# A change to a kernel

A Trainium2 kernel in raw Bass. Each change is traced through the code before it is run; then its result is given, and at the end why.

## The inputs

From the reference program:

~~~python
D_MODEL = 1024
BATCH = 1
SEQ = 512
DEPTH = 1
HEAD_DIM = 128
HEADS_PER_GROUP = 4
DILATION_GROUPS = ((128, 1), (512, 4), (2048, 16))
N_GROUPS = 3
ATT_WIDTH = HEADS_PER_GROUP * HEAD_DIM
QKV_WIDTH = N_GROUPS * ATT_WIDTH
BAND_BLOCK = 128
LRU_WIDTH = D_MODEL
LRU_BLOCKS = 16
LRU_BLOCK_DIM = LRU_WIDTH // LRU_BLOCKS
CONV_WIDTH = 4
LRU_C = 8.0
N_BRANCHES = 2
NORM_EPS = 1e-6
NEG_INF = -1e30
SPLIT_SIZES = (QKV_WIDTH, QKV_WIDTH, QKV_WIDTH, ATT_WIDTH, LRU_WIDTH, LRU_WIDTH, N_BRANCHES * D_MODEL)
IN_WIDTH = 3 * QKV_WIDTH + ATT_WIDTH + 2 * LRU_WIDTH + N_BRANCHES * D_MODEL
DEPTH_2 = 2
GRID_W = 64
CTX_LEN = 256
D_MIX = D_MODEL
N_MIXERS = 4
GROUP_W = D_MIX // N_MIXERS
N_PARTS = 10
D_IN = N_PARTS * GROUP_W
CONV_A_K = 31
DIFF_HEADS = 4
DIFF_DQK = GROUP_W // (2 * DIFF_HEADS)
DIFF_DV = 2 * DIFF_DQK
ROPE_HALF = DIFF_DQK // 2
ROPE_BASE = 10000.0
Q_BLOCK = 128
CHUNK = 128
SG_GROUPS = 4
SG_DIM = GROUP_W // SG_GROUPS
CONV_D_K = 3
D_FF = 4 * D_MODEL
def setup_inputs(seed=0):
    out = dict(first_inputs(seed))
    for name, value in second_inputs(seed + 1).items():
        if name != "x":
            out[name + "_2"] = value
    return out
def setup_inputs(seed=0):
    import zlib
    import numpy as np
    out = dict(_drawn_inputs(seed))
    spreads = {}
    factors = {'b_mod': 3.873,
     'g_pre': 3.011,
     'conv_b': 6.335,
     'b_rg': 60.387,
     'b_ig': 48.782,
     'g_post': 3.747,
     'conv_a_b_2': 8.0,
     'ln_a_g_2': 7.551,
     'ln_a_b_2': 64.0,
     'lam_q1_2': 4.619,
     'lam_k1_2': 6.512,
     'lam_q2_2': 8.0,
     'lam_k2_2': 8.0,
     'subln_g_2': 7.421,
     'sg_ln_g_2': 8.0,
     'sg_ln_b_2': 64.0,
     'sg_b_2': 7.877,
     'norm2_g_2': 4.059}
    for name, (base, spread) in spreads.items():
        noise = np.random.default_rng([zlib.crc32(name.encode()), seed]).standard_normal(out[name].shape)
        drawn = base * np.exp(spread * noise) if base else spread * noise
        out[name] = __import__('jax').numpy.asarray(drawn.astype(out[name].dtype))
    for name, factor in factors.items():
        out[name] = (out[name] * factor).astype(out[name].dtype)
    return out
~~~

## The kernel

This version passes the check below. Parts that the changes do not touch are left out, as marked.

~~~python
import math
from contextlib import ExitStack
import numpy as np
import concourse.bass as bass
from concourse import mybir
F32 = mybir.dt.float32
F32R = mybir.dt.float32r
ACT = mybir.ActivationFunctionType
ALU = mybir.AluOpType
AX_X = mybir.AxisListType.X
P = 128
D = 1024
KT = D // P
T = 512
TC = 256
DH = 128
EPS = 1e-6
TX = T + TC
NEG = -1e30
CW = 256
WF = KT * CW
L2 = 2
GW = 256
TAPS_A = 31
FF = 4096
NFB = FF // D
XPA = TX + 60
XPD = TX + 4
CONV_STEPS = 2 * TAPS_A
QSCALE = 32 ** -0.5
W_IN_ORDER = (0, 1, 2, 3, 4, 6, 5, 8, 9, 7)
Y_ORDER = (4, 5, 6, 7, 0, 1, 2, 3)
# ... lines 33 to 40 left out
QK_AT, V_AT, G_AT = (0, 7, 14, 17), (3, 10), (6, 13)
C_L = C_WO + N_WO
N_WIN, N_WOUT, N_FF = 10, 4, 8 * NFB
# ... lines 44 to 96 left out
class Plan:
    def __init__(self, l):
        self.per = 5 if l == 0 else 4
        self.units = 4 * self.per
        self.cut = 3 * self.per
# ... lines 102 to 104 left out
    def start(self, v):
        return self.a + 3 * v if v < self.cut else self.b + 3 * (v - self.cut)
    def scores(self, v):
        return self.start(v) - 3
    def turned(self, v):
        return self.start(v) + 2
# ... lines 111 to 116 stand in the diff
    def __init__(self, nc, base):
        self.nc, self.base = nc, ceil32(base)
    def at(self, name, shape, kb, dt=F32):
        n = 4
        for s in shape[1:]:
            n *= s
        assert self.base + int(kb * 1024) + n <= self.nc.sbuf_usable_end, name
        return self.nc.alloc_sbuf_tensor_at(name, list(shape), dt, offset=self.base + int(kb * 1024))
class Chain:
    def __init__(self, eng, sem):
        self.eng, self.sem, self.n = eng, sem, 0
    def link(self, ins):
        ins.then_inc(self.sem, 1)
        self.n += 1
        self.eng.wait_ge(self.sem, self.n)
# ... lines 132 to 136 left out
class Side:
    def __init__(self, sem, name, w, st, bc, sd, rs, nt):
        self.w, self.nj = w, w // P
# ... lines 140 to 143 left out
        self.scaled, self.high, self.shifted, self.low = (
            sem(f"{name}_{x}") for x in ("scaled", "high", "shifted", "low"))
def tile(ap, i):
    return ap[:, bass.ds(i, 1), :].rearrange("p o t -> p (o t)")
def build(nc, wst, mst, cbt, vec, xrs, xin, cin, gst, cst, msk, rop, row, sgw, sgb, out):
    with ExitStack() as ctx:
        m = Map(nc, nc.sbuf_base)
        def sem(name):
            return ctx.enter_context(nc.semaphore(name))
# ... lines 153 to 162 left out
        cT = m.at("cT", [P, KT, TC], 76)
# ... lines 164 to 188 left out
        coef = [scol(16), scol(16)]
# ... lines 190 to 194 left out
        sv_sum, sv_mean, sv_sq, sv_sd, sv_rs = (scol(6) for _ in range(5))
        assert cols[0] <= 512
        banks = ctx.enter_context(nc.psum_tensor("banks", [P, 8, 512], F32))
        acc = banks[:, 0:4, :].rearrange("p (c b) t -> p c (b t)", c=2)
        aux = banks[:, 4:8, :]
        flat = banks[:].rearrange("p a b -> p (a b)")
        ctx_acc = banks[:, 1, :].rearrange("p (c t) -> p c t", c=2)
# ... lines 202 to 236 left out
        ntc = m.at("ntc", [P, 3, TC], 204.84375)
        nsq1 = m.at("nsq1", [P, KT, TC], 152)
        hch = m.at("hch", [P, KT, TC], 128, F32R)
        hcl = m.at("hcl", [P, KT, TC], 136, F32R)
        rope = m.at("rope", [P, 2, T], 90.5)
# ... lines 242 to 247 stand in the diff
        yca = m.at("yca", [P, 2, TX], 144)
        aconv = m.at("aconv", [P, 2, XPA - 30], 150.5)
# ... lines 250 to 252 left out
        svn = m.at("svn", [P, 6, GW], 156.75)
        ug = m.at("ug", [P, 2, TX], 162.75)
        cx = m.at("cx", [P, 2, XPD], 168.75)
        sqm = m.at("sqm", [P, 2, TX], 174.8125)
# ... lines 257 to 268 left out
        stack = [m.at(f"stack{b}", [P, 4, TX], 60 + 12 * b, F32R) for b in range(2)]
# ... lines 270 to 274 left out
        relu = m.at("relu", [P, 2, TX], 192)
# ... lines 276 to 287 left out
        acc_ready = [sem(f"acc_ready{c}") for c in range(2)]
        acc_free = [sem(f"acc_free{c}") for c in range(2)]
# ... lines 290 to 295 left out
        x_kept, x_again = sem("x_kept"), sem("x_again")
        stacked = [sem(f"stacked{b}") for b in range(2)]
        x_back = [sem(f"x_back{b}") for b in range(2)]
        SX = Side(sem, "x_norm", T, aux[:, 3, 0:4], aux[:, 1, 0:T], sdx, rsx, ntx)
        SC = Side(sem, "c_norm", TC, aux[:, 0, 0:2], aux[:, 2, 0:TC], sdq, rsq, ntc)
# ... lines 301 to 304 left out
        lru_ps, lru_ri, lru_ta, lru_z, lru_sq, lru_out, lru_hi, lru_lo = (
            sem(f"lru_{x}") for x in ("ps", "ri", "ta", "z", "sq", "out", "hi", "lo"))
# ... lines 307 to 311 left out
        mix_done, mxh_done, mxl_done = sem("mix_done"), sem("mxh_done"), sem("mxl_done")
        x_done, post_scaled = sem("x_done"), sem("post_scaled")
# ... lines 314 to 320 stand in the diff
            sem(f"ln_{x}") for x in ("mean", "cen", "sq", "st", "sd", "rs", "bc", "t", "fin", "gelu"))
        sv_cen, sv_squared, sv_root = (sem(f"sv_{x}") for x in ("cen", "squared", "root"))
# ... lines 323 to 333 stand in the diff
        n_mix, n_ff, c_mix, c_ff = [], [], [], []
        for l in range(L2):
            n_mix.append(Norm(SX, True))
# ... lines 337 to 412 left out
        def layer(pe, l, gemm, norm_sums, norm_spread, wait_low, weights, step):
# ... lines 414 to 416 left out
            nj = 6 if l == 0 else 4
            p = PLAN[l]
            u0 = p.u0
            def rotated(b, n):
                for c in range(2):
                    pe.wait_ge(acc_free[c], n + 1)
                for c in range(2):
                    last = pe.matmul(aux[:, 2 * b + c, :], perm, qk[b][:, c, 0:T], start=True, stop=True)
                last.then_inc(rot, 1)
            def by_token(n, s, blocks, place, at):
                wh, wl = (w.rearrange("p (k f) -> p k f", k=KT) for w in (whi[s][:], wlo[n % W_RING][:]))
                for i, b in enumerate(blocks):
                    hi, lo, o = (hxh, hxl, P * b) if b < 4 else (hch, hcl, P * (b - 4))
                    for k in range(KT):
                        at(KT * i + k)
                        pe.matmul(place(b), hi[:, k, o:o + P], wh[:, k, :], start=(k == 0), stop=False)
                        pe.matmul(place(b), lo[:, k, o:o + P], wh[:, k, :], start=False, stop=False)
                        last = pe.matmul(place(b), hi[:, k, o:o + P], wl[:, k, :], start=False, stop=(k == KT - 1))
                return last
            def scores(v):
# ... lines 437 to 443 stand in the diff
                    pe.wait_ge(q_e, u0 + v)
                if v == p.cut:
# ... lines 446 to 497 left out
            def variances():
                pe.wait_ge(m_sq, l + 1)
# ... lines 500 to 521 left out
            def fill(g):
                for v in range(p.units):
                    if g == p.scores(v):
                        scores(v)
                    if g == p.values(v):
                        values(v)
                    if g == p.turned(v):
                        turn(v)
                if g == p.mean:
                    means()
                if g == p.sums:
                    variances()
                if g == p.spread:
                    spread()
                if g == p.mix:
                    s_mixed()
# ... lines 538 to 548 stand in the diff
                elif j == 4:
                    weights(base + 4)
                    for c in range(2):
# ... lines 552 to 558 stand in the diff
                n = base + j
# ... lines 560 to 579 stand in the diff
                fill(g)
            def o_turned(c):
                pe.wait_ge(o_n, 2 * l + c + 1)
                pe.wait_ge(q_on, u0 + p.units)
# ... lines 584 to 587 left out
            gemm(base, 0, own, ready=lambda k: pe.wait_ge(y_lo, KT * l + Y_ORDER.index(k) + 1),
                 between={(0, 0): lambda: o_turned(0), (0, 2): lambda: o_turned(1)}, order=Y_ORDER)
# ... lines 590 to 593 left out
            if l == 0:
# ... lines 595 to 600 left out
                for c in range(2):
# ... lines 602 to 607 left out
                    last.then_inc(acc_ready[c], 1)
                n += 1
                weights(n)
                for k in range(KT):
                    if k == 4:
                        norm_sums(SX, n_ff[0], nsq2)
                    wait_low(SC, c_ff[0], k)
# ... lines 615 to 634 left out
            for b in range(0, NFB):
                for kind in range(2):
                    for i in range(4):
# ... lines 638 to 640 left out
                        if l == 0 and n == base + N_FF - 1:
# ... lines 642 to 647 left out
                            for c in range(2):
# ... lines 649 to 652 left out
                                last.then_inc(acc_ready[c], 1)
                            norm_spread(SX, n_mix[1])
                            continue
                        ready = None
                        if (kind, i) == (1, 0):
                            ready = lambda k: pe.wait_ge(f_lo, KT * b + (KT * NFB * l + k + 1))
                        gemm(n, i % 2, hid if kind else own, ready=ready)
        def layer_act(act, l, split, norm_square, norm_root, norm_high, mod_shift):
            base = C_L + l * N_L
            two = l == 0
            wx = TX if two else T
            nj = wx // P
            p = PLAN[l]
            u0 = p.u0
            act.wait_ge(lam_s, l + 1)
            act.activation(lam_x, lam_p, ACT.Exp).then_inc(lam_e, 1)
            def high(b):
                w = TX if two or b else T
                act.wait_ge(roped, 4 * l + 2 * b + 2)
                act.activation(qk_h[b][:, :, 0:w], qk[b][:, :, 0:w], ACT.Copy).then_inc(qk_hi, 1)
            for j, (dst, func) in enumerate(((av, ACT.Copy), (sigt, ACT.Sigmoid), (qk[0], ACT.Copy),
                                             (qk[1], ACT.Copy),
# ... lines 675 to 683 stand in the diff
                        act.activation(dst[:, c, 0:T], acc[:, c, 0:T], func)
                        ins = act.activation(dst[:, c, T:TX], acc[:, c, T:TX], func, scale=QSCALE)
                    elif j == 1 and two:
                        act.activation(dst[:, c, 0:T], acc[:, c, 0:T], func)
                        ins = act.activation(dst[:, c, T:TX], acc[:, c, TX:TX + TC], func)
# ... lines 689 to 715 stand in the diff
                    if j == 6:
                        act.wait_ge(qk_kept[1], 32 * (l + 1))
# ... lines 718 to 728 stand in the diff
            def upto(g):
                while done[0] + 8 < g and done[0] < 80:
# ... lines 731 to 750 left out
            def scaled(v):
# ... lines 752 to 758 left out
            def out(v):
# ... lines 760 to 764 left out
                act.activation(ptd[:, v % 2, 0:w], turned[:, 0:w], ACT.Copy).then_inc(q_pt, 1)
            def square_o(c):
                act.wait_ge(q_on, u0 + p.units * (c + 1) // 2)
                act.activation(osq[:, 0:nj, :], onat[:, 0:nj, c * P:(c + 1) * P], ACT.Square).then_inc(o_sq, 1)
# ... lines 769 to 773 left out
            def run(v0, v1):
                for part in range(2):
                    exp(v0, part)
                for v in range(v0, v1):
                    if v + 1 < v1:
                        exp(v + 1, 0)
                    if v > v0:
                        scaled(v - 1)
                    if v + 1 < v1:
                        exp(v + 1, 1)
                    if p.turned(v) < 80:
                        out(v)
            run(0, p.cut)
            scaled(p.cut - 1)
            act.wait_ge(acc_free[1], base + 7)
            for j in range(nj):
# ... lines 790 to 803 stand in the diff
            act.wait_ge(m_st, l + 1)
            act.activation(lnd[:, 0:nj], ps_st[:, 0:nj], ACT.Sqrt, bias=epsc, scale=1.0 / GW).then_inc(m_sd, 1)
# ... lines 806 to 816 left out
            def y_high(i):
# ... lines 818 to 822 left out
                elif k in (6, 7):
                    act.wait_ge(acc_free[1], base + N_WIN)
# ... lines 825 to 835 left out
            act.wait_ge(acc_ready[1], base + N_WIN)
# ... lines 837 to 886 left out
            def ff(b, end=False):
                for i in range(2):
                    for s in range(2):
                        n = 8 * b + (base + 2 * i + s)
                        for c in range(2):
                            t = 4 * i + 2 * s + c
                            f0 = KT * b + (KT * NFB * l + t)
                            act.wait_ge(acc_ready[c], n + 1)
                            act.wait_ge(f_sq, f0 + 1)
                            act.activation(relu[:, c, 0:wx], acc[:, c, 0:wx], ACT.Relu).then_inc(acc_free[c], 1)
# ... lines 897 to 900 left out
                            ins.then_inc(f_hi, 1)
                        split(n + 2)
                for i in range(4):
                    if end and i < 3:
# ... lines 905 to 910 stand in the diff
                ff(b, end=(b == NFB - 1))
            n = base + N_FF - 1
            if l == 0:
                for c in range(2):
                    act.wait_ge(x_free, c + 1)
                    if c:
# ... lines 917 to 925 stand in the diff
                    act.wait_ge(acc_free[c], n + 1)
                    norm_square(SX, xT, nsqf, KT - 2 + c)
                norm_root(SX, n_fin)
        def layer_dve(dve, link, l, split, norm_inverse, norm_scale, modulate, modulation, coefficients):
            base = C_L + l * N_L
            two = l == 0
            wx = TX if two else T
            nj = wx // P
# ... lines 934 to 938 left out
            dve.tensor_reduce(lam_p, scr.rearrange("p (i d) -> p i d", i=2), AX_X, ALU.add).then_inc(lam_s, 1)
            dve.wait_ge(lam_e, l + 1)
# ... lines 941 to 947 left out
            def rotate(b):
                src, scale = qk[b], (QSCALE, 1.0)[b]
                dve.wait_ge(ld_rope[l], 16)
                dve.wait_ge(rot, 2 * l + b + 1)
                for c in range(2):
# ... lines 953 to 957 left out
                    dve.tensor_tensor(src[:, c, 0:T], src[:, c, 0:T], tmp[:, 0:T], ALU.add).then_inc(roped, 1)
            def low(b):
                w = TX if two or b else T
                dve.wait_ge(qk_hi, 2 * l + b + 1)
                dve.tensor_tensor(qk_l[b][:, :, 0:w], qk[b][:, :, 0:w], qk_h[b][:, :, 0:w].bitcast(F32), ALU.subtract
                                  ).then_inc(qk_lo, 1)
            taps = [0]
            def conv(count):
                for _ in range(min(count, CONV_STEPS - taps[0])):
                    tap, c = taps[0] // 2, taps[0] % 2
                    w = vcol(f"caw{l}", c * TAPS_A + tap, 1)
                    if tap == 0:
                        ins = dve.tensor_scalar(aconv[:, c, 0:wc], gpad[:, c, 0:wc], w, vcol(f"cab{l}", c, 1),
                                                ALU.mult, ALU.add)
                    else:
                        dve.wait_ge(conv_step, CONV_STEPS * l + taps[0] - 1)
                        ins = dve.scalar_tensor_tensor(aconv[:, c, 0:wc], gpad[:, c, tap:tap + wc], w,
                                                       aconv[:, c, 0:wc], ALU.mult, ALU.add)
                    ins.then_inc(conv_step, 1)
                    taps[0] += 1
            for j in range(5):
                n = base + j
                if j == 1:
                    dve.wait_ge(pads, l + 1)
                    for c in range(2):
                        dve.wait_ge(acc_free[c], n + 1)
                        for o, d, w in ((0, 15, T), (T, T + 45, TC))[:2 if two else 1]:
# ... lines 985 to 1005 stand in the diff
                    ins = dve.memset(cx[:, :, o:o + w], 0.0)
                ins.then_inc(cx_zero, 1)
            def evict(j, c):
                n = base + j
                if j == 5 and c:
                    cx_pads()
# ... lines 1012 to 1021 stand in the diff
                    ins = dve.tensor_tensor(dconv[:, c, 0:T], acc[:, c, 0:T], dconv[:, c, 0:T], ALU.mult)
                    if two and c:
                        ins = dve.tensor_tensor(dconv[:, :, T + 2:T + 2 + TC], ctx_acc, dconv[:, :, T + 2:T + 2 + TC],
# ... lines 1025 to 1031 stand in the diff
                for tap in range(3):
                    for c in range(2):
                        w = vcol(f"cdw{l}", 3 * c + tap, 1)
# ... lines 1035 to 1075 left out
            def sub_norm(c):
# ... lines 1077 to 1079 left out
                for h in range(2):
                    d = c * P + 64 * h
                    o3 = onat[:, 0:nj, d:d + 64]
                    link(dve.tensor_tensor(o3, o3, ors[:, o + h:o + 2 * nj:2].rearrange("p (g o) -> p g o", o=1)
                                           .to_broadcast([P, nj, 64]), ALU.mult))
                    ins = dve.scalar_tensor_tensor(o3, o3, 1.0 - lam_init,
# ... lines 1086 to 1107 stand in the diff
                for o, so, w in ((0, 0, T), (T, T + 30, TC))[:2 if two else 1]:
                    ins = dve.tensor_tensor(yca[:, c, o:o + w], aconv[:, c, so:so + w], score[:, o:o + w], ALU.subtract)
            ins.then_inc(m_cen, 1)
# ... lines 1111 to 1121 stand in the diff
            dve.wait_ge(m_bc, l + 1)
# ... lines 1123 to 1128 stand in the diff
                if i:
                    dve.wait_ge(s_out, 2 * l + 1)
                dve.wait_ge(sg_bias, 2 * l + 2)
                dve.scalar_tensor_tensor(tmp[:, 0:wx].rearrange("p (j q) -> p j q", q=P),
                                         ps[:, 0:wx].rearrange("p (j q) -> p j q", q=P), vcol(f"sgg{l}", c, 1),
                                         bsg[:, c:c + 1, :].to_broadcast([P, nj, P]), ALU.mult, ALU.add
# ... lines 1135 to 1143 stand in the diff
                src = {4: ug, 6: dconv, 0: yca}.get(k - c)
                x = src[:, c, 0:T] if src is not None else y_att[c][:, 0:T]
                o = T + 2 if src is dconv else T
                xc = src[:, c, o:o + TC] if src is not None else y_att[c][:, T:TX]
# ... lines 1148 to 1160 left out
            def residual(t, c, part, segs, done):
                for z in segs:
                    dst, o, w = ((xT, 0, T), (cT, T, TC))[z]
# ... lines 1164 to 1172 left out
            for j in range(N_WOUT - 1):
                n = base + j
                for c in range(2):
                    dve.wait_ge(acc_ready[c], n + 1)
# ... lines 1177 to 1179 left out
            def last_x(c):
                dve.wait_ge(acc_ready[c], n + 1)
# ... lines 1182 to 1199 left out
            def ff(b, end=False):
                for i in range(2):
                    for s in range(2):
                        n = 8 * b + (base + 2 * i + s)
                        for c in range(2):
# ... lines 1205 to 1207 left out
                            dve.tensor_tensor(fsq[:, c, 0:wx], relu[:, c, 0:wx], relu[:, c, 0:wx], ALU.mult
                                              ).then_inc(f_sq, 1)
                            dve.wait_ge(f_sq, f0 + 3)
                            dve.wait_ge(f_hi, f0 + 1)
# ... lines 1212 to 1215 left out
                            ins.then_inc(f_lo, 1)
                        split(n + 2)
                        ff_modulation(b, 2 * i + s)
                for i in range(4):
                    n = 8 * b + (base + 4 + i)
                    if end and two and i == 3:
# ... lines 1222 to 1225 left out
                        for c in range(2):
                            dve.wait_ge(acc_ready[c], n + 1)
                            residual(KT - 2 + c, c, 1, (1,), acc_free[c])
                        for c in range(2):
# ... lines 1230 to 1235 stand in the diff
                        dve.wait_ge(acc_ready[c], n + 1)
                        residual(2 * i + c, c, 1, both, acc_free[c])
                    if not (end and (not two and i > 1)):
# ... lines 1239 to 1246 left out
        def _(sync):
# ... lines 1248 to 1251 left out
            def load_w(n):
                sync.wait_ge(acc_ready[1], n - W_RING + 1)
# ... lines 1254 to 1270 left out
            sync.wait_ge(acc_ready[1], N_FIRST)
# ... lines 1272 to 1277 left out
            def keep_x(l):
                if l:
                    sync.wait_ge(x_free, 2)
                else:
                    sync.wait_ge(x_done, KT)
# ... lines 1283 to 1304 stand in the diff
                                       qk_dram[l][2 * b + part, h // 2, rows_, 0:w].rearrange("(i d) t -> d i t", i=2)
                                       ).then_inc(stacked[h % 2], 16)
            def bring_back(l, part):
                p = PLAN[l]
                sync.wait_ge(q_s, p.u0 + p.per * (3 + part))
                k = slice(6, KT) if part else slice(0, 6)
                sync.dma_start(xT[:, k, :], x_dram[l][:, k, :]).then_inc(x_back[part], 16)
                if part and l == 0:
                    sync.dma_start(cT[:], cin).then_inc(x_back[1], 16)
            for n in range(N_CHUNKS):
# ... lines 1315 to 1318 left out
                if n == C_PB:
                    sync.wait_ge(acc_ready[1], C_PB)
# ... lines 1321 to 1327 left out
                    load_w(n + W_RING)
                if l >= 0 and j == 2:
# ... lines 1330 to 1336 stand in the diff
                    bring_back(l, j // 9)
            for k in range(KT):
# ... lines 1339 to 1342 left out
        def _(pool):
            def add_square(d, q, sq, k):
                pool.wait_ge(d.squared, KT * q.i + k + 1)
                if k > 1:
                    pool.wait_ge(d.added, q.a + k - 1)
                pool.tensor_tensor(sq[:, 0, :], sq[:, 0, :], sq[:, k, :], ALU.add).then_inc(d.added, 1)
            def context_low(q, turns=range(KT)):
                for k in turns:
                    pool.wait_ge(SC.shifted, KT * q.m + k + 1)
                    pool.tensor_tensor(hcl[:, k, :], ntc[:, k % 3, :], hch[:, k, :].bitcast(F32), ALU.subtract
                                       ).then_inc(SC.low, 1)
            def add_squares(d, q, sq):
                for k in range(1, KT - 1):
                    add_square(d, q, sq, k)
# ... lines 1357 to 1359 left out
            pool.wait_ge(acc_ready[1], C_PB)
            pool.dma_start(cT[:], cin).then_inc(ld_ctx, 16)
# ... lines 1362 to 1365 left out
            context_low(c_mix[0], range(4))
            add_square(SX, n_post, nsq, 5)
            context_low(c_mix[0], range(4, KT))
            add_square(SX, n_post, nsq, 6)
# ... lines 1370 to 1377 stand in the diff
                pool.dma_start(bsg[:], sgb[l]).then_inc(ld_sg, 16)
                for k in range(1, KT - 1):
                    if l == 0:
                        add_square(SC, c_ff[0], nsqc, k)
# ... lines 1382 to 1386 left out
        def _(pe):
            def gemm(n, s, rhs, first=False, ready=None, between={}, order=tuple(range(KT)), at=None, fill=None):
                weights(n)
                steps = [(k, c) for k in order for c in range(2)] if ready else \
                    [(k, c) for c in range(2) for k in order]
                for k, c in steps:
                    if (c, k) in between:
                        between[c, k]()
                    if fill:
                        fill(n, KT * c + k)
                    if k == order[0] and not first:
                        pe.wait_ge(acc_free[c], n if at is None else n - 3 if n < 6 else n - 1)
                    if ready and c == 0:
                        ready(k)
                    last = step(n, s, k, c, rhs, order, at and (lambda r: at(n, c)))
                    if k == order[-1]:
                        last.then_inc(acc_ready[c], 1)
            def norm_sums(d, q, sq, slot=KT - 1):
                pe.wait_ge(d.added, q.a + KT - 2)
                for j in range(d.nj):
                    pe.matmul(d.st[:, j:j + 1], sq[:, 0, j * P:(j + 1) * P], ones[:, 0:1], start=(j == 0), stop=False,
                              skip_group_check=True)
                pe.wait_ge(d.squared, KT * (q.i + 1))
                for j in range(d.nj):
                    last = pe.matmul(d.st[:, j:j + 1], sq[:, slot, j * P:(j + 1) * P], ones[:, 0:1], start=False,
                                     stop=True, skip_group_check=True)
                last.then_inc(d.summed, 1)
            def norm_spread(d, q):
                pe.wait_ge(d.inverted, q.i + 1)
                for j in range(d.nj):
                    last = pe.matmul(d.bc[:, j * P:(j + 1) * P], d.rs[:, j:j + 1].to_broadcast([P, P]), ident,
                                     start=True, stop=True)
                last.then_inc(d.spread, 1)
            def wait_low(d, q, k):
                pe.wait_ge(d.low, KT * q.m + k + 1)
# ... lines 1422 to 1435 left out
            def fill(n, i):
                attend(pe, 16 * (n - FILLED) + i)
# ... lines 1438 to 1528 left out
        def _(act):
# ... lines 1530 to 1532 left out
            def split(n):
                if n < 5:
                    act.wait_ge(w_next[n - N_FIRST], 16)
                else:
                    act.wait_ge(w_loaded[n % W_RING], 16 * ((n - 5) // W_RING) + 16)
                if n > N_FIRST:
                    act.wait_ge(acc_ready[1], n - 1 if n > 5 else n - 3)
                act.activation(whi[n % 2 if n > N_FIRST else n][:], raw[w_place(n)][:], ACT.Copy).then_inc(w_hi, 1)
            def norm_square(d, src, sq, k):
                act.activation(sq[:, k, :], src[:, k, :], ACT.Square).then_inc(d.squared, 1)
            def norm_root(d, q):
                act.wait_ge(d.summed, q.i + 1)
                act.activation(d.sd, d.st, ACT.Sqrt, bias=epsc, scale=1.0 / D).then_inc(d.rooted, 1)
            def norm_high(d, q, hi, k, shift):
                act.wait_ge(d.scaled, KT * q.m + k + 1)
                act.activation(hi[:, k, :], d.nt[:, k % 3, :], ACT.Identity, bias=shift).then_inc(d.high, 1)
                if d is SC:
                    act.wait_ge(d.high, KT * q.m + k + 1)
                    act.activation(d.nt[:, k % 3, :], d.nt[:, k % 3, :], ACT.Identity, bias=shift).then_inc(d.shifted, 1)
            def mod_shift(part, k, z):
                o = mod2_0 + 2 * (3 * KT * part + k) + z
                return small[:, o:o + 1]
# ... lines 1555 to 1584 left out
            def evict(n, c):
                act.wait_ge(acc_ready[c], n + 1)
                if n in G_AT:
                    dst = att[:, 2 * G_AT.index(n) + c, :]
                elif n in range(V_AT[0], G_AT[0]) or n in range(V_AT[1], G_AT[1]):
                    p = n // V_AT[1]
                    dst = vb[p][:, n - V_AT[p], 2 * c:2 * c + 2, :].rearrange("p a d -> p (a d)")
                else:
                    h = sum(n >= i for i in QK_AT) - 1
                    dst = qkb[h % 2][:, 2 * (n - QK_AT[h]) + c, :]
# ... lines 1595 to 1689 left out
        def _(dve):
            chain = Chain(dve, dve_step)
            link = chain.link
            def split(n):
                r = w_place(n)
                dve.wait_ge(w_hi, n + 1 - N_FIRST)
                dve.tensor_tensor(wlo[r][:], raw[r][:], whi[n % 2 if n > N_FIRST else n][:].bitcast(F32), ALU.subtract
                                  ).then_inc(w_lo, 1)
# ... lines 1698 to 1714 left out
            def norm_inverse(d, q):
                dve.wait_ge(d.rooted, q.i + 1)
                dve.reciprocal(d.rs, d.sd).then_inc(d.inverted, 1)
            def norm_scale(d, q, src, k, scale):
                if k == 0:
                    dve.wait_ge(d.spread, q.i + 1)
                if k >= 3:
                    dve.wait_ge(d.low, KT * q.m + k - 2)
                dve.scalar_tensor_tensor(d.nt[:, k % 3, :], src[:, k, :], scale, d.bc, ALU.mult, ALU.mult
                                         ).then_inc(d.scaled, 1)
# ... lines 1725 to 1728 left out
            def mod_shift(part, k, z):
                o = mod2_0 + 2 * (3 * KT * part + k) + z
                return small[:, o:o + 1]
# ... lines 1732 to 1914 left out
def layout(inp):
# ... lines 1916 to 1932 left out
    for l in range(L2):
        parts = _columns(inp["w_in_2"][l], CW)
# ... lines 1935 to 2015 left out
~~~

## The check

Each version is built for the chip and then run in the instruction-level simulator with its race detector on. The run must end, and the outputs must be finite and agree with the reference within bounds. A version can fail by a data race, a semaphore race, a deadlock, NaN or inf, wrong values, a read of memory that it has not written, or a refusal by the build. The simulator fills memory that was never written with NaN and refuses most reads of bytes that still belong to an earlier tile.

## Change 1, to the kernel above

~~~diff
--- before.py
+++ after.py
@@ -111,6 +111,9 @@
     def values(self, v):
         return self.start(v) + 4
 PLAN = [Plan(_l) for _l in range(L2)]
+STACKED = ((0, 1, 0, 1), (0, 1, 1, 0))
+def stacks_in(l, h):
+    return (24 * l + (16, 0, 24)[h]) if h in (0, 2) else 8 * (2 * l + h // 2 + 1)
 def ceil32(n):
     return (n + 31) // 32 * 32
 class Map:
@@ -242,6 +245,7 @@
         rows = m.at("rows", [P, 192], 95.25)
         nsq2 = m.at("nsq2", [P, KT, T], 144)
         nsqc = m.at("nsqc", [P, KT, TC], 160)
+        nsqm = m.at("nsqm", [P, KT, TC], 136)
         nsq3 = m.at("nsq3", [P, KT - 1, T], 192)
         nsqf = m.at("nsqf", [P, KT, T], 176)
         gpad = m.at("gpad", [P, 2, XPA], 144)
@@ -314,7 +318,7 @@
         ld_ctx, ld_vec = sem("ld_ctx"), sem("ld_vec")
         ld_sg = sem("ld_sg")
         ld_rope, ld_rows = ([sem(f"ld_{x}{l}") for l in range(L2)] for x in ("rope", "rows"))
-        lam_s, lam_e, lam_ok = sem("lam_s"), sem("lam_e"), sem("lam_ok")
+        lam_s, lam_e = sem("lam_s"), sem("lam_e")
         glu, cx_zero, conv_step = sem("glu"), sem("cx_zero"), sem("conv_step")
         rot, roped = sem("rot"), sem("roped")
         m_mean, m_cen, m_sq, m_st, m_sd, m_rs, m_bc, m_t, m_fin, gelus = (
@@ -323,11 +327,12 @@
         s_nat, s_mix, s_out, sg_bias = (sem(x) for x in ("sg_nat", "sg_mix", "sg_out", "sg_bias"))
         pads, d_step, d_taps = sem("pads"), sem("d_step"), sem("d_taps")
         y_hi, y_lo = sem("y_hi"), sem("y_lo")
+        ctx_out = sem("ctx_out")
         q_s, q_m, q_e, q_w, q_t, q_pt, q_o, q_on = (
             sem(f"diff_{x}") for x in ("s", "m", "e", "w", "t", "pt", "o", "on"))
         o_sq, o_var, o_sd, o_n, o_t = (sem(f"sub_{x}") for x in ("sq", "var", "sd", "n", "t"))
         sg_added = sem("sg_added")
-        f_relu, f_hi, f_sq, f_lo = (sem(f"ff_{x}") for x in ("relu", "hi", "sq", "lo"))
+        f_hi, f_sq, f_lo = (sem(f"ff_{x}") for x in ("hi", "sq", "lo"))
         qk_hi, qk_lo = sem("qk_hi"), sem("qk_lo")
         stored = sem("stored")
         n_pre, n_post = Norm(SX, True), Norm(SX, False)
@@ -437,7 +442,7 @@
                 h, j = v // p.per, v % p.per
                 st = stack[h % 2]
                 if j == 0:
-                    pe.wait_ge(stacked[h % 2], 16 * 8 * (2 * l + h // 2 + 1))
+                    pe.wait_ge(stacked[h % 2], 16 * stacks_in(l, h))
                 if v == 0:
                     pe.wait_ge(roped, 4 * l + 4)
                 else:
@@ -538,11 +543,10 @@
             for j in range(5):
                 rhs = XC if j in (3, 4) or l == 0 and j > 1 else X
                 if j == 0:
-                    gemm(base, 0, rhs, first=(l == 0), ready=lambda k: wait_low(SX, n_mix[l], k))
+                    gemm(base, 0, rhs, first=(l == 0), ready=lambda k: wait_low(SX, n_mix[l], k),
+                         between={(0, 5): lambda: norm_sums(SC, c_mix[1], nsqm)} if l else {})
                 elif j == 1 and l:
-                    gemm(base + 1, 1, rhs, between={(1, 4): lambda: norm_sums(SC, c_mix[1], nsqc)})
-                elif j == 2 and l:
-                    gemm(base + 2, 0, rhs, between={(0, 4): lambda: norm_spread(SC, c_mix[1])})
+                    gemm(base + 1, 1, rhs, between={(0, 1): lambda: norm_spread(SC, c_mix[1])})
                 elif j == 3:
                     wait_low(SC, c_mix[l], KT - 1)
                     gemm(base + 3, 1, rhs, between={(0, 3): lambda: rotated(0, base + 2)})
@@ -552,7 +556,7 @@
                         pe.wait_ge(acc_free[c], base + 4)
                         by_token(base + 4, 0, (3 * c, 3 * c + 1, 3 * c + 2),
                                  lambda b: acc[:, c, CW * (b - 3 * c):CW * (b - 3 * c) + CW],
-                                 lambda i: rotated(1, base + 3) if (c, i) == (0, 9) else None).then_inc(acc_ready[c], 1)
+                                 lambda i: rotated(1, base + 3) if (c, i) == (0, 3) else None).then_inc(acc_ready[c], 1)
                 else:
                     gemm(base + j, j % 2, rhs)
             for j in range(5, N_WIN):
@@ -560,20 +564,24 @@
                 weights(n)
                 if j == 5:
                     per = 3 if l == 0 else 2
-                    pe.wait_ge(acc_free[1], n)
+                    def at(i):
+                        if (c, i) == (0, 2 * per):
+                            pe.wait_ge(acc_free[1], n)
+                        if i % per == 0:
+                            fill(8 * c + i // per)
                     for c in range(2):
                         pe.wait_ge(acc_free[c], n)
                         by_token(n, 1, (2 * c, 2 * c + 1, 4 + c)[:per],
                                  lambda b: acc[:, c, CW * (b % 2):CW * (b % 2) + CW] if b < 4 else ctx_acc[:, b - 4, :],
-                                 lambda i: fill(8 * c + i // per) if i % per == 0 else None).then_inc(acc_ready[c], 1)
+                                 at).then_inc(acc_ready[c], 1)
                     continue
                 for c in range(2):
                     for k in range(KT):
                         fill(16 * (j - 5) + 8 * c + k)
                         if k == 0:
                             pe.wait_ge(acc_free[c], n)
-                        if k == 0 and c == 0:
-                            pe.wait_ge(acc_free[1], n)
+                        if k == 0 and c == 0 and l == 0:
+                            pe.wait_ge(ctx_out, j - 5)
                         last = step(n, j % 2, k, c, own, at=lambda r: ctx_acc[:, c, :] if r[2] else acc[:, c, 0:T])
                     last.then_inc(acc_ready[c], 1)
             for g in range(80, 90):
@@ -675,9 +683,8 @@
                                              (vnat[:].rearrange("p (c i) f -> p c (i f)", c=2), ACT.Copy))):
                 n = base + j
                 wj = TX if two or j in (3, 4) else T
-                if j == 2 and l:
-                    for k in range(4):
-                        norm_high(SC, c_mix[1], hch, k, mod_shift(0, k, 1))
+                if j > 2:
+                    high(j - 3)
                 for c in range(2):
                     act.wait_ge(acc_ready[c], n + 1)
                     if j == 2 and two:
@@ -689,27 +696,23 @@
                     else:
                         ins = act.activation(dst[:, c, 0:wj], acc[:, c, 0:wj], func)
                     ins.then_inc(acc_free[c], 1)
-                    if j == 2 and l and c == 0:
+                    if j == 1 and l and c == 0:
                         for k in range(4, KT):
                             norm_high(SC, c_mix[1], hch, k, mod_shift(0, k, 1))
-                    if j > 2 and c == 0:
-                        high(j - 3)
                 if j == 0 and l:
-                    for k in range(KT):
-                        act.wait_ge(acc_free[k % 2], base - 4 + k // 2 + 1)
-                        norm_square(SC, cT, nsqc, k)
-                if j == 1 and l:
-                    norm_root(SC, c_mix[1])
+                    for k in range(4):
+                        norm_high(SC, c_mix[1], hch, k, mod_shift(0, k, 1))
                 split(n + 2)
             def evict(j, c):
                 n = base + j
                 if j == 5:
                     act.wait_ge(qk_kept[0], 32 * (l + 1))
+                    act.wait_ge(stacked[0], 16 * stacks_in(l, 0))
                     act.wait_ge(acc_ready[c], n + 1)
-                    ins = act.activation(svn[:, 2 * c:2 * c + 2, :].rearrange("p b f -> p (b f)"), acc[:, c, 0:T], ACT.Copy)
                     if two and c:
-                        ins = act.activation(svn[:, 4:6, :], ctx_acc, ACT.Copy)
-                    ins.then_inc(acc_free[c], 1)
+                        act.activation(svn[:, 4:6, :], ctx_acc, ACT.Copy).then_inc(ctx_out, 1)
+                    act.activation(svn[:, 2 * c:2 * c + 2, :].rearrange("p b f -> p (b f)"), acc[:, c, 0:T], ACT.Copy
+                                   ).then_inc(acc_free[c], 1)
                 elif j < 8:
                     dst = (ug, cx)[j - 6]
                     o = 1 if j == 7 else 0
@@ -718,11 +721,10 @@
                     if j == 7:
                         act.wait_ge(cx_zero, l + 1)
                     act.wait_ge(acc_ready[c], n + 1)
-                    ins = act.activation(dst[:, c, o:o + T], acc[:, c, 0:T], ACT.Copy)
                     if two and c:
-                        o = T + (3 if j == 7 else 0)
-                        ins = act.activation(dst[:, :, o:o + TC], ctx_acc, ACT.Copy)
-                    ins.then_inc(acc_free[c], 1)
+                        oc = T + (3 if j == 7 else 0)
+                        act.activation(dst[:, :, oc:oc + TC], ctx_acc, ACT.Copy).then_inc(ctx_out, 1)
+                    act.activation(dst[:, c, o:o + T], acc[:, c, 0:T], ACT.Copy).then_inc(acc_free[c], 1)
                 if c and j < 9:
                     split(n + 2)
             done = [0]
@@ -790,14 +792,14 @@
                 ins = act.activation(svn[:, j, :], svn[:, j, :], ACT.Gelu_apprx_tanh, accum_out=sv_sum[:, j:j + 1])
             ins.then_inc(gelus, 1)
             act.activation(ug[:, :, 0:wx], ug[:, :, 0:wx], ACT.Gelu_apprx_tanh).then_inc(gelus, 1)
-            square_o(0)
             upto(p.mean)
+            act.wait_ge(m_cen, l + 1)
+            act.activation(sqm[:, :, 0:wx], yca[:, :, 0:wx], ACT.Square).then_inc(m_sq, 1)
             act.wait_ge(sv_cen, l + 1)
             for j in range(nj):
                 ins = act.activation(svq[:, j, :], svn[:, j, :], ACT.Square, accum_out=sv_sq[:, j:j + 1])
             ins.then_inc(sv_squared, 1)
-            act.wait_ge(m_cen, l + 1)
-            act.activation(sqm[:, :, 0:wx], yca[:, :, 0:wx], ACT.Square).then_inc(m_sq, 1)
+            square_o(0)
             act.wait_ge(sv_squared, l + 1)
             act.activation(sv_sd[:, 0:nj], sv_sq[:, 0:nj], ACT.Sqrt, bias=epsc, scale=1.0 / GW).then_inc(sv_root, 1)
             upto(p.sums)
@@ -905,6 +907,8 @@
                         for c in range(2):
                             act.wait_ge(acc_free[c], 8 * b + base + 4 + i + 1)
                             norm_square(SX, xT, (nsq3, nsqf)[l], 2 * i + c)
+                            if two:
+                                norm_square(SC, cT, nsqm, 2 * i + c)
                     if not (end and (l == L2 - 1 and i > 1 or i == 3)):
                         split(8 * b + (base + 4 + i + 2))
             for b in range(NFB):
@@ -917,9 +921,13 @@
                         act.wait_ge(SX.added, n_mix[1].a + 1)
                     act.activation(nsq3[:, 1 if c else KT - 2, :], xT[:, KT - 2 + c, :], ACT.Square).then_inc(SX.squared, 1)
                 norm_root(SX, n_mix[1])
+                for c in range(2):
+                    act.wait_ge(acc_free[c], n + 1)
+                    norm_square(SC, cT, nsqm, KT - 2 + c)
                 act.wait_ge(coefs, 3)
                 for k in range(KT):
                     norm_high(SX, n_mix[1], hxh, k, mod_shift(0, k, 0))
+                norm_root(SC, c_mix[1])
                 split(n + 2)
             else:
                 for c in range(2):
@@ -985,21 +993,24 @@
                             ins = dve.tensor_tensor(gpad[:, c, d:d + w], av[:, c, o:o + w], sigt[:, c, o:o + w], ALU.mult)
                         ins.then_inc(glu, 1)
                     dve.wait_ge(glu, 2 * l + 2)
-                    if l:
-                        norm_inverse(SC, c_mix[1])
+                if j == 0 and l:
+                    for k in range(4):
+                        norm_scale(SC, c_mix[1], cT, k, coef[0][:, 2 * k + 1:2 * k + 2])
+                if j == 1 and l:
+                    for k in range(4, KT):
+                        norm_scale(SC, c_mix[1], cT, k, coef[0][:, 2 * k + 1:2 * k + 2])
                 if j == 2:
-                    if l:
-                        for k in range(KT):
-                            conv(1)
-                            norm_scale(SC, c_mix[1], cT, k, coef[0][:, 2 * k + 1:2 * k + 2])
-                    else:
-                        conv(13)
+                    conv(13 if two else 11)
                 if j > 2:
                     rotate(j - 3)
+                    if j == 4:
+                        split(n + 1)
                     low(j - 3)
-                    conv(7 if two else 9)
-                split(n + 2)
+                    conv((7, 9)[j - 3] if two else 11)
+                if j != 3:
+                    split(n + 2)
             def cx_pads():
+                dve.wait_ge(stacked[0], 16 * stacks_in(l, 0))
                 for b in range(2):
                     dve.wait_ge(qk_kept[b], 32 * (l + 1))
                 for o, w in ((0, 1), (T + 1, 2), (TX + 3, 1))[:3 if two else 2]:
@@ -1012,10 +1023,11 @@
                 if j == 8:
                     dve.wait_ge(acc_free[1], n)
                     dve.wait_ge(acc_ready[c], n + 1)
-                    ins = dve.tensor_tensor(cx[:, c, 1:1 + T], acc[:, c, 0:T], cx[:, c, 1:1 + T], ALU.mult)
                     if two and c:
-                        ins = dve.tensor_tensor(cx[:, :, T + 3:T + 3 + TC], ctx_acc, cx[:, :, T + 3:T + 3 + TC], ALU.mult)
-                    ins.then_inc(acc_free[c], 1)
+                        dve.tensor_tensor(cx[:, :, T + 3:T + 3 + TC], ctx_acc, cx[:, :, T + 3:T + 3 + TC], ALU.mult
+                                          ).then_inc(ctx_out, 1)
+                    dve.tensor_tensor(cx[:, c, 1:1 + T], acc[:, c, 0:T], cx[:, c, 1:1 + T], ALU.mult
+                                      ).then_inc(acc_free[c], 1)
                 if j == 9:
                     dve.wait_ge(d_taps, 2 * l + 2)
                     dve.wait_ge(acc_ready[c], n + 1)
@@ -1025,7 +1037,12 @@
                                                 ALU.mult)
                     ins.then_inc(acc_free[c], 1)
                 if c and j < 8:
-                    split(n + 2)
+                    due[0] = n + 2
+            due = [None]
+            def weights_due():
+                if due[0] is not None:
+                    split(due[0])
+                due[0] = None
             def short_conv():
                 wd = XPD - 2 if two else T
                 dve.wait_ge(acc_free[1], base + 9)
@@ -1086,22 +1103,21 @@
                                                    rows[:, 0:64].rearrange("p (o d) -> p o d", o=1).to_broadcast([P, nj, 64]),
                                                    ALU.mult, ALU.mult)
                 ins.then_inc(o_n, 1)
-            def run(v0, v1, count, late=()):
+            def run(v0, v1, more=0, late=()):
                 maxima(v0)
                 for v in range(v0, v1):
                     if v + 1 < v1:
                         maxima(v + 1)
+                    weights_due()
                     combine(v)
-                    conv(count)
+                    if v0 == 0:
+                        conv(3 if v < more else 2)
                     if v in late:
                         late[v]()
-            run(0, p.cut, 3)
+            run(0, p.cut, CONV_STEPS - taps[0] - 2 * p.cut)
             conv(CONV_STEPS)
             def by_row(col):
                 return col[:, 0:nj].rearrange("p (j o) -> p j o", o=1).to_broadcast([P, nj, GW])
-            dve.wait_ge(gelus, 2 * l + 1)
-            link(dve.tensor_scalar(sv_mean[:, 0:nj], sv_sum[:, 0:nj], 1.0 / GW, None, ALU.mult))
-            dve.tensor_tensor(svn[:, 0:nj, :], svn[:, 0:nj, :], by_row(sv_mean), ALU.subtract).then_inc(sv_cen, 1)
             upto(p.mean)
             dve.wait_ge(m_mean, l + 1)
             for c in range(2):
@@ -1111,11 +1127,16 @@
             for c in range(2):
                 dve.scalar_tensor_tensor(bsg[:, c, :], score[:, 1024 + P * c:1024 + P * c + P], vcol(f"sgb{l}", c, 1),
                                          bsg[:, c, :], ALU.mult, ALU.add).then_inc(sg_bias, 1)
+            dve.wait_ge(gelus, 2 * l + 1)
+            link(dve.tensor_scalar(sv_mean[:, 0:nj], sv_sum[:, 0:nj], 1.0 / GW, None, ALU.mult))
+            dve.tensor_tensor(svn[:, 0:nj, :], svn[:, 0:nj, :], by_row(sv_mean), ALU.subtract).then_inc(sv_cen, 1)
+            weights_due()
             sub_sums(0)
             dve.wait_ge(sv_root, l + 1)
             link(dve.reciprocal(sv_rs[:, 0:nj], sv_sd[:, 0:nj]))
             dve.tensor_tensor(snat[:, 0:nj, :], svn[:, 0:nj, :], by_row(sv_rs), ALU.mult).then_inc(s_nat, 1)
             upto(p.sums)
+            weights_due()
             dve.wait_ge(m_sd, l + 1)
             dve.reciprocal(lnr[:, 0:nj], lnd[:, 0:nj]).then_inc(m_rs, 1)
             upto(p.spread)
@@ -1123,6 +1144,7 @@
             for c in range(2):
                 dve.tensor_tensor(yca[:, c, 0:wx], yca[:, c, 0:wx], score[:, 0:wx], ALU.mult).then_inc(m_t, 1)
             upto(p.mix)
+            weights_due()
             dve.wait_ge(gelus, 2 * l + 2)
             for i, (c, ps) in enumerate(((1, score), (0, turned))):
                 dve.wait_ge(s_mix, 2 * l + i + 1)
@@ -1135,9 +1157,10 @@
                                          ).then_inc(sg_added, 1)
                 dve.wait_ge(sg_added, 2 * l + i + 1)
                 dve.tensor_tensor(ug[:, c, 0:wx], tmp[:, 0:wx], ug[:, c, 0:wx], ALU.mult).then_inc(s_out, 1)
-            run(p.cut, p.units, 0, late={p.cut: short_conv, p.cut + 1: lambda: split(base + N_WIN),
+            run(p.cut, p.units, late={p.cut: short_conv, p.cut + 1: lambda: split(base + N_WIN),
                                          p.cut + 2: lambda: sub_norm(0)})
             upto(89)
+            weights_due()
             def y_low(i):
                 k = Y_ORDER[i]
                 c = k % 2
@@ -1230,6 +1253,7 @@
                             dve.wait_ge(acc_free[c], n + 1)
                         coefficients(1)
                         modulate(SX, n_mix[1], xT, hxh, hxl, 0, 0)
+                        norm_inverse(SC, c_mix[1])
                         split(n + 2)
                         continue
                     for c in range(2):
@@ -1283,22 +1307,28 @@
                 sync.dma_start(x_dram[l], xT[:]).then_inc(x_kept, 16)
             def keep_qk(l, b):
                 w = TX if l == 0 or b else T
-                sync.wait_ge(qk_lo, 2 * l + b + 1)
+                if b == 0:
+                    sync.wait_ge(x_kept, 16 * (l + 1))
+                    sync.wait_ge(SX.low, KT * (n_mix[l].m + 1))
+                    sync.wait_ge(SC.scaled, KT * (c_mix[l].m + 1))
                 for part, src in enumerate((qk_h[b], qk_l[b])):
+                    sync.wait_ge((qk_hi, qk_lo)[part], 2 * l + b + 1)
+                    for i in range(4):
+                        if STACKED[b][i] == part:
+                            for e in range(2):
+                                sync.dma_start(stack[0][32 * i:32 * i + 32, 2 * b + e, 0:w].bitcast(F32),
+                                               src[32 * e:32 * e + 32, 0, 0:w].bitcast(F32)).then_inc(stacked[0], 16)
                     sync.dma_start(qk_dram[l][2 * b + part, :, :, 0:w].rearrange("c p t -> p c t"), src[:, :, 0:w].bitcast(F32)
                                    ).then_inc(qk_kept[b], 16)
             def load_stack(l, h):
                 p = PLAN[l]
                 if h < 2:
-                    sync.wait_ge(x_kept, 16 * (l + 1))
-                    sync.wait_ge(SX.low, KT * (n_mix[l].m + 1))
-                    sync.wait_ge(SC.scaled, KT * (c_mix[l].m + 1))
                     for b in range(2):
                         sync.wait_ge(qk_kept[b], 32 * (l + 1))
                 else:
                     sync.wait_ge(q_s, p.u0 + p.per * (h - 1))
                 rows_ = slice(64 * (h % 2), 64 * (h % 2) + 64)
-                for b, parts in enumerate(((0, 1, 0, 1), (0, 1, 1, 0))):
+                for b, parts in enumerate(STACKED):
                     w = TX if l == 0 or b else T
                     for i, part in enumerate(parts):
                         sync.dma_start(stack[h % 2][32 * i:32 * i + 32, 2 * b:2 * b + 2, 0:w].bitcast(F32),
@@ -1330,7 +1360,6 @@
                     keep_qk(l, 0)
                 if l >= 0 and j == 3:
                     keep_qk(l, 1)
-                    load_stack(l, 0)
                 if l >= 0 and 3 < j < 7:
                     load_stack(l, j - 3)
                 if l >= 0 and j in (7, 9):
@@ -1370,8 +1399,9 @@
             add_squares(SX, n_mix[0], nsq2)
             for l in range(L2):
                 if l:
-                    add_squares(SX, n_mix[1], nsq3)
-                    add_squares(SC, c_mix[1], nsqc)
+                    for k in range(1, KT - 1):
+                        add_square(SX, n_mix[1], nsq3, k)
+                        add_square(SC, c_mix[1], nsqm, k)
                     context_low(c_mix[1])
                 pool.wait_ge(roped, 4 * l + 4)
                 pool.dma_start(wsT[:], sgw[l]).then_inc(ld_sg, 16)
~~~

### Trace

1. The diff in order.
- `STACKED` names the parts of a stack, `stacks_in` gives the DMA counts for `stacked[0]`, `stacked[1]`.
- `nsqm` at 136 KiB, 8 KiB long; `lam_ok` and `f_relu` dropped; `ctx_out` added.
- PE `scores`: new threshold on `stacked`.
- PE j=0 and j=1 of layer 1: `norm_sums(SC)` moves to (0,5) of chunk base, `norm_spread(SC)` to (0,1) of chunk base+1; `rotated(1)` moves from step 9 to 3.
- PE j≥5: the wait on `acc_free[1]` moves inside chunk 5, and in layer 0 `ctx_out` takes its place in chunks 6 to 9.
- ACT j<5: `high` moves before the evictions; `norm_high(SC)` k=0..3 goes after j=0, and k=4..7 after j=1, c=0.
- ACT `evict`: context part first, with `ctx_out`. Squares of `cT` move into the end of layer 0's FF; `square_o(0)` moves later.
- DVE: `norm_scale(SC)` k=0..3 at j=0 and k=4..7 at j=1; conv counts change; splits are deferred through `due`; `norm_inverse(SC)` goes to the end of layer 0.
- sync: `keep_qk` also fills `stack[0]`; `load_stack(l, 0)` is gone. Pool interleaves the SX and SC adds.

2. Do the stack counts agree? `stacks_in` gives 16, 8, 24, 16 in layer 0 and 40, 24, 48, 32 in layer 1. `keep_qk` issues 4 values of i times 2 of e = 8 DMAs for each b, so 16 for h=0; h=2 adds 8, making 24 per layer. The numbers match. The source `src[32 * e:32 * e + 32, 0, ...]` is head 0's rows 0..31 and 32..63, and the old DRAM read with "(i d) t -> d i t" put those same rows into places 2b and 2b+1.

3. Can `stack[0]` land on live data? It covers 60 to 72 KiB, below `cT` at 76. `keep_qk(l, 0)` now waits on `x_kept`, `SX.low` and `SC.scaled`, the three waits taken out of `load_stack`. The reads of `qk_h` and `qk_l` by these DMAs are guarded in `evict(5)` and `cx_pads` by `stacked[0], 16 * stacks_in(l, 0)`. The h=2 DMAs wait on `q_s`, which PE raises only after its own wait on that count, so they cannot fill it early.

4. Is `nsqm` over live bytes? 136..144 KiB is exactly `hcl`. The first write to it waits for `acc_free[c] >= 8 * b + base + 4 + i + 1` with b=NFB-1, after the kind-0 gemms that read `hcl`. The next `hcl` write is `context_low(c_mix[1])`, after `shifted`, `scaled`, `spread` and `summed`. It is therefore behind the matmuls that read slots 0 and 7.

5. Does the end of layer 0 move? ACT: `norm_root(SX)`, squares 6 and 7 of `cT`, `norm_high(SX)` for eight k, `norm_root(SC)`, split. Pool's SX add 6 comes before SC add 6, so `norm_root(SX)` does not wait on the later squares. DVE: modulate, then `norm_inverse(SC)`, which needs `rooted`, which needs `summed` from PE at (0,5) of chunk base. PE needs base's weights there, split one trip earlier, and `SX.low` 1..6, already produced by modulate. This part moves.

6. Do chunks 5 to 9 order the context bank? `ctx_acc` is bank 1; `acc[:, 0, 0:T]` is bank 0. The increments of `ctx_out` are one each for j=5,6,7,8, and PE waits for 1,2,3,4 at j=6..9. In chunk 5 the context block starts at step 16, and the wait stands at step 6. Ordered.

7. Layer 1, j=0, by hand. PE finishes base, raising `acc_ready[0]` and `acc_ready[1]`. ACT evicts both halves, so `acc_free[0]` and `acc_free[1]` reach base+1, then reaches `norm_high(SC, ..., k=0)`. PE starts base+1, passes `acc_free[0] >= base+1`, and at (0,1) runs `norm_spread(SC)`. DVE at j=0 passes `spread` and issues scales 0, 1, 2. Scale 3 waits for `low` 1; Pool gives it after ACT's `shifted`. ACT completes highs 0..3 and splits base+2, with DVE after it.

8. Layer 1, j=1. ACT runs
`for c in range(2): act.wait_ge(acc_ready[c], n + 1)` ... `ins.then_inc(acc_free[c], 1)`,
and after c=0 comes `if j == 1 and l and c == 0: for k in range(4, KT): norm_high(SC, c_mix[1], hch, k, ...)`.
After c=0, `acc_free[0]` = base+2 and `acc_free[1]` = base+1. The first `norm_high` there does `act.wait_ge(d.scaled, KT * q.m + k + 1)` with k=4, so it needs the fifth scale of this norm. At that point only four exist.

9. Who issues scale 4? DVE at j=1, in program order: `dve.wait_ge(pads, l + 1)`, then `for c in range(2): dve.wait_ge(acc_free[c], n + 1)` with n+1 = base+2, the products into `gpad`, `dve.wait_ge(glu, 2 * l + 2)`, and only then `for k in range(4, KT): norm_scale(...)`. For c=0 the wait passes. For c=1 it needs `acc_free[1] >= base+2`.

10. Can anything else raise `acc_free[1]` to base+2? The j=1 half is evicted by ACT into `sigt`, and that copy carries the increment; it stands behind the blocked `norm_high(k=4)`. PE's own wait `acc_free[c] >= n` before chunk n shows the count after chunk base+1 is base+2, so the value is not available early. DVE's residuals finished at count base. So ACT waits for DVE's scale 4 while DVE waits for ACT's c=1 eviction. In the old code the highs stood at j=2 and the DVE scales at j=2 had no `acc_free` wait in front, so that circle did not exist.

11. Does layer 0 stop or race first? There the SC blocks are off (`and l`). `high(0)` before eviction 3 needs `roped`, from `rotated(0)` inside gemm base+3, which waits for `acc_free` at base+3: already met. `rotated(1)` waits for base+4, raised by eviction 3, which follows `high(0)`. `high(1)` before eviction 4 needs only that rotation. DVE's `split(n + 1)` at j=4 is chunk base+5, the one skipped at j=3. It moves. The deferred `due` splits depend on `maxima`, `combine` and `upto`, left out, so a dropped split is undecided; it too would stop the run.

12. Weighing. The circle in steps 8 to 10 depends on no timing: both queues run in program order and every schedule reaches it at layer 1's second chunk. PE then stops at base+3, or earlier at missing weights, and the outputs never come. Nothing printed shows a race before it; the places of `qk_h` and `qk_l` are left out and remain a small doubt. The forecast is a deadlock between ACT and DVE over `SC.scaled` and `acc_free[1]`.

Verdict before the run: it deadlocks (chance of passing: 3 in 100).

### Result

The version deadlocked.

~~~text
DeadlockException: Deadlock detected!
simulate(): machine quiescent with 54 timeline(s) still parked — deadlock:
  core 0 I-14019: parked on SemWait { wait: SyncWait { sync_type: semaphore, id: 155, ant_name: Some("c_norm_scaled"), wait_mode: sem_ge_imm, wait_value: Some(21), wait_reg: None }, receive_overhead_ns: 8 }
  core 0 I-16756: parked on SemWait { wait: SyncWait { sync_type: semaphore, id: 127, ant_name: Some("acc_free1"), wait_mode: sem_ge_imm, wait_value: Some(94), wait_reg: None }, receive_overhead_ns: 7 }
  core 0 I-651: parked on SemWait { wait: SyncWait { sync_type: semaphore, id: 125, ant_name: Some("acc_ready1"), wait_mode: sem_ge_imm, wait_value: Some(95), wait_reg: None }, receive_overhead_ns: 0 }
[cut]
~~~

## Trying a fix

Step 10 found it: the message's `c_norm_scaled` at 21 is ACT's high k=4, and `acc_free1` at 94 is DVE's glu wait. The first needs the second to pass. Evicting c=1 before those highs breaks the circle and leaves the scales in place.

~~~diff
--- before.py
+++ after.py
@@ -697,5 +697,5 @@
                         ins = act.activation(dst[:, c, 0:wj], acc[:, c, 0:wj], func)
                     ins.then_inc(acc_free[c], 1)
-                    if j == 1 and l and c == 0:
+                    if j == 1 and l and c == 1:
                         for k in range(4, KT):
                             norm_high(SC, c_mix[1], hch, k, mod_shift(0, k, 1))
~~~

ACT now raises `acc_free[1]` before high 4, so DVE finishes `gpad` and issues the scales; scale 7 needs `low` 5, which high 4 feeds. The low parts are still awaited by PE before chunk base+3. No count changes. The remaining risk is a later fault in layer 1 that the stop hid, such as bytes of a left-out tile; layer 0 has already run the same deferred splits. Chance of passing: 82 in 100.

The patched version passed the check.

The run confirms that the circle is gone and that no further fault shows in the simulator; the patched version was not run on a chip. The patch cures the fault. It gives up the overlap of highs 4 to 7 with the c=1 half of chunk base+1. By the printed waits, putting DVE's scales 4 to 7 ahead of its `pads` wait would also break the circle. "DVE's glu wait" is inexact: it is the `acc_free[c]` wait before the products, not the one on `glu`.

## Why change 1 failed

The rule comes from the code: each engine meets its waits in program order, and here each wait's only producer stands behind the other wait. Before the change both blocks stood at j=2, where ACT had already issued both evictions of chunk base+1. A chip would hang too: the waits are circular in the program itself, and the Trainium skill lists an unsatisfiable set of semaphore waits as a cause of hangs.

The trace in hindsight. The forecast was right. Steps 8 to 10 decided it.

Step 12 is false in "PE then stops at base+3, or earlier at missing weights": chunk base+2 has its weights, split at j=0 on both engines, but needs `acc_free[1]` at base+2 before its c=1 half. PE stops inside chunk base+2.

Step 5 is false in "`SX.low` 1..6": at (0,5) `between` runs before `ready(5)`, so only 1..5 have been required.

Step 10's "had no `acc_free` wait in front" holds only within trip j=2. The same `acc_free[c]` waits stood ahead of the old scales, at j=1; they did no harm because ACT's evictions that meet them stood ahead of the highs.

The patched version settles for the simulator the left-out doubts: the deferred `due` splits of step 11 and the places of `qk_h` and `qk_l` in step 12. It keeps those lines and passes.

To carry over. When a wait, or the work that meets it, is moved in an engine's program, list the waits ahead of its producer, and check that none needs, directly or through another engine, an increment queued behind that wait. Where the scratch is a ring, count also how far the producer can run before it needs the consumer.
